# A change to a kernel

A Trainium2 kernel in Tile. Each change is traced through the code before it is run; then its result is given, and at the end why.

## The inputs

From the reference program:

~~~python
D_MODEL = 1024
BATCH = 1
SEQ = 1024
DEPTH = 2
GRID_W = 64
CTX_LEN = 256
EPS = 1e-6
N_MOD = 6
RET_HEADS = 4
RET_DK = 128
RET_DV = 128
RET_CHUNK = 128
ROPE_BASE = 10000.0
FNET_GROUPS = 4
FNET_CH = 128
DN_HEADS = 4
DN_DK = 128
DN_DV = 128
DN_CHUNK = 64
DN_CONV = 3
SGU_GROUPS = 4
SGU_CH = 128
SGU_CHUNK = 128
MOE_GROUPS = 4
MOE_EXP_PER_GROUP = 8
MOE_EXPERTS = MOE_GROUPS * MOE_EXP_PER_GROUP
MOE_TOP_K = 2
MOE_HIDDEN = 512
MOE_BLOCK = 128
RET_QK = RET_HEADS * RET_DK
RET_V = RET_HEADS * RET_DV
FNET_W = FNET_GROUPS * FNET_CH
E_K = RET_QK
E_V = 2 * RET_QK
E_G = 2 * RET_QK + RET_V
E_F = 2 * RET_QK + 2 * RET_V
EVEN_IN = E_F + FNET_W
EVEN_MIX = RET_V + FNET_W
DN_QK = DN_HEADS * DN_DK
DN_V = DN_HEADS * DN_DV
SGU_W = SGU_GROUPS * SGU_CH
O_K = DN_QK
O_V = 2 * DN_QK
O_Z = 2 * DN_QK + DN_V
O_A = O_Z + DN_V
O_U = O_A + 4 * DN_HEADS
O_S = O_U + SGU_W
ODD_IN = O_S + SGU_W
ODD_MIX = DN_V + SGU_W
kernel_name = 'hybrid_prefix_diffusion_block'
F32 = jnp.float32
~~~

The reference program's inputs, by name, type and shape:

~~~text
x: float32 [1, 1024, 1024]
c: float32 [1, 1024]
ctx: float32 [1, 256, 1024]
c_ctx: float32 [1024]
norm1_w: float32 [2, 1024]
norm2_w: float32 [2, 1024]
ada_w: float32 [2, 1024, 6144]
ada_b: float32 [2, 6144]
even_w_in: float32 [1, 1024, 2560]
ret_decay_logit: float32 [1, 2, 4]
ret_gn_w: float32 [1, 512]
even_w_out: float32 [1, 1024, 1024]
odd_w_in: float32 [1, 1024, 3088]
dn_conv_w: float32 [1, 3, 1536]
dn_a_log: float32 [1, 2, 4]
dn_dt_bias: float32 [1, 2, 4]
dn_norm_w: float32 [1, 128]
sgu_w: float32 [1, 4, 128, 128]
sgu_b: float32 [1, 4, 128]
odd_w_out: float32 [1, 1024, 1024]
router_g_w: float32 [2, 1024, 4]
router_g_b: float32 [2, 4]
router_e_w: float32 [2, 1024, 32]
router_e_b: float32 [2, 32]
moe_w_gate: float32 [2, 32, 1024, 512]
moe_w_up: float32 [2, 32, 1024, 512]
moe_w_down: float32 [2, 32, 512, 1024]
final_norm_w: float32 [1024]
~~~

## The kernel

This version passes the check below. Parts that the changes do not touch are left out, as marked.

~~~python
import math
from contextlib import ExitStack
import numpy as np
import concourse.bass as bass
import concourse.tile as tile
from concourse import mybir
F32 = mybir.dt.float32
F32R = mybir.dt.float32r
BF16 = mybir.dt.bfloat16
F16 = mybir.dt.float16
I32 = mybir.dt.int32
AF = mybir.ActivationFunctionType
OP = mybir.AluOpType
AX = mybir.AxisListType
PSUM = bass.MemoryType.PSUM
DRAM = bass.MemoryType.DRAM
P = 128
D = 1024
KD = D // P
NCTX = 256
NLAT = 1024
NTOK = NCTX + NLAT
EPS = 1e-6
BLKS = [(0, 256), (256, 512), (768, 512)]
ORDER1 = [6, 5, 7, 4, 8, 3, 9, 2]
PREP, CHAIN = 3, 2
def host_consts():
    c = {}
    t = np.arange(NLAT)
    inv = np.power(np.float32(10000.0), -(np.arange(32, dtype=np.float32)) / np.float32(32)).astype(np.float32)
    row = (t // 64).astype(np.float32)
    col = (t % 64).astype(np.float32)
    ang = np.concatenate([row[:, None] * inv, col[:, None] * inv], -1).astype(np.float32).astype(np.float64)
    cs, sn = np.cos(ang).T.astype(np.float32), np.sin(ang).T.astype(np.float32)
# ... lines 35 to 68 left out
    tv = [list(range(10)), [n - 2 for n in ORDER1] + [0, 0]]
# ... lines 70 to 72 left out
class Lane:
    def __init__(self, gens, n):
        self.wait, self.live, self.n = list(gens), [], n
    def run(self, times):
        for _ in range(times):
            while self.wait and len(self.live) < self.n:
                self.live.append(self.wait.pop(0))
            if not self.live:
                return
            self.live = [g for g in self.live if (g() if callable(g) else next(g, 0) is None)]
class Emit:
# ... lines 84 to 86 left out
    def copy_act(self, out, in_, scale=1.0):
        self.nc.scalar.activation(out, in_, AF.Copy, scale=scale)
    def rsqrt(self, pool, x, n, name, scale=1.0, eps=EPS):
# ... lines 90 to 95 left out
        v.tensor_scalar(out=xe, in0=x, scalar1=scale, scalar2=eps, op0=OP.mult, op1=OP.add)
# ... lines 97 to 106 left out
    def split(self, pool, raw, shape, name, after=None):
        hi = pool.tile(shape, F32R, name=name + "h", tag=name + "h")
        lo = pool.tile(shape, F32R, name=name + "l", tag=name + "l")
        a = self.nc.scalar.activation(hi, raw, AF.Copy)
        b = self.nc.vector.tensor_tensor(out=lo, in0=raw, in1=hi.bitcast(F32), op=OP.subtract)
# ... lines 112 to 117 left out
        m(ps, lhsT=lh, rhs=rh, start=start, stop=False)
        m(ps, lhsT=lh, rhs=rl, start=False, stop=False)
        m(ps, lhsT=ll, rhs=rh, start=False, stop=stop)
    def run(self, upto=99):
        tc, nc = self.tc, self.nc
        with ExitStack() as st:
            self.cst = st.enter_context(tc.tile_pool(name="cst", bufs=1))
            self.dr = st.enter_context(tc.tile_pool(name="dr", bufs=1, space=DRAM))
            self.rt = st.enter_context(tc.tile_pool(name="rt", bufs=1))
            self.consts()
            self.ada_setup()
            self.xs = [self.t["ctx"][0, 0:128], self.t["ctx"][0, 128:256]] + [self.t["x"][0, i * 128:(i + 1) * 128] for i in range(8)]
            self.rawn = 2112
            self.tags = {"op": ("op", 2), "lg": ("lg", 1)}
            with tc.tile_pool(name="raw", bufs=4, reuse_waits="tile") as self.raw:
                self.layer0_a()
                if upto <= 1:
                    return
                self.layer0_b()
                if upto <= 2:
                    self.nc.sync.dma_start(self.dbg["x1"], self.x1_d)
                    self.nc.sync.dma_start(self.dbg["h2"], self.h2_d)
                    self.nc.sync.dma_start(self.dbg["lgt"], self.lgt)
                    return
                self.layer1_pre()
                self.moe(0, 0, self.layer1_ws)
            self.raw = self.wring
            self.layer1()
            self.moe(1, 2)
            self.wst.close()
    def consts(self):
        nc, t = self.nc, self.t
        self.ident = self.cst.tile([P, P], F32, name="ident")
        nc.sync.dma_start(self.ident, t["k_ident"])
        self.id16 = self.cst.tile([P, P], F16, name="id16")
        nc.vector.tensor_copy(self.id16, self.ident)
        self.one = self.cst.tile([P, 1], F32, name="one1")
        nc.vector.memset(self.one, 1.0)
        self.rq = self.cst.tile([P, 8, 4], F32, name="rq")
        self.idm = self.cst.tile([P, P], F16, name="idm")
        nc.vector.tensor_scalar(out=self.idm, in0=self.ident, scalar1=-4096.0, scalar2=None, op0=OP.mult)
    def ada_setup(self):
        nc, t, c = self.nc, self.t, self.cst
# ... lines 161 to 176 left out
    def ada_steps(self, layer, blk, pool, ps):
        nc, t = self.nc, self.t
        box = {}
        def step(k):
            w = self.raw.tile([P, self.rawn], F32, name="raw", tag="raw")[:, 0:2048]
            nc.sync.dma_start(w, t["ada_w"][layer, k * P:(k + 1) * P, blk * 2048:(blk + 1) * 2048])
            if k == 0:
                acc = box["a"] = ps.tile([P, 512], F32, name="adaps", tag="ada", bufs=1)
                b = pool.tile([4, 512], F32, name="adab", tag="adab", bufs=1)
                nc.sync.dma_start(b, t["ada_b"][layer, blk * 2048:(blk + 1) * 2048].rearrange("(j c) -> j c", j=4))
# ... lines 187 to 202 left out
            S, A, nw = [(self.Sc, self.Ac, self.n1c), (self.S2c, None, None), (None, self.A2c, self.n2c)][blk]
            for i in range(2):
                if S is not None:
                    nc.vector.tensor_copy(col(S[:, layer, i]), tv[:, :, 2 * blk:2 * blk + 2, i])
                if A is not None:
                    j = 2 if blk == 0 else 0
                    nc.vector.scalar_tensor_tensor(out=col(A[:, layer, i]), in0=tv[:, :, j:j + 2, i], scalar=1.0, in1=col(nw[:, layer]), op0=OP.add, op1=OP.mult)
            if blk > 0:
                for j in range(4):
                    c0 = blk * 2048 + j * 512
                    nc.gpsimd.dma_start(self.mods[layer][:, c0:c0 + 512], row[32 * j:32 * j + 2, :])
        return [lambda k=k: step(k) for k in range(KD)]
    def bcast(self, pool, src, name, bufs=None):
# ... lines 216 to 218 left out
    def mod_row(self, layer, which, i):
        return self.mods[layer][which:which + 1, i * D:(i + 1) * D]
    def mod_scale(self, pool, layer, w, which, i, name):
        a = self.bcast(pool, self.mod_row(layer, which, i), name)
# ... lines 223 to 227 left out
    def transpose_in(self, ps, x, xt):
        nc = self.nc
        for half in range(2):
# ... lines 231 to 233 left out
            nc.scalar.activation(xt[:, half * 4:half * 4 + 4, :], tp, AF.Copy)
    def norm_T(self, wk, ps, x):
# ... lines 236 to 239 left out
        r = self.rsqrt(wk, ss, 1, "nr", scale=1.0 / D)
# ... lines 241 to 244 left out
    def modulate(self, layer, i, hT, xt):
# ... lines 246 to 248 left out
        hi, lo = [h[:, :, o:o + P] for h in hT[b]]
        for k in range(KD):
            nc.vector.tensor_scalar(out=xt[:, k], in0=xt[:, k], scalar1=self.Ac[:, layer, w, k:k + 1],
                                    scalar2=self.Sc[:, layer, w, k:k + 1], op0=OP.mult, op1=OP.add)
        nc.scalar.activation(hi, xt, AF.Copy)
# ... lines 254 to 257 left out
    def wpiece(self, pool, W, c0, n=2):
        nc = self.nc
        raw = self.raw.tile([P, self.rawn], F32, name="raw", tag="raw")[:, 0:KD * n * P].rearrange("p (k c) -> p k c", k=KD)
        nc.sync.dma_start(raw, W[:, c0:c0 + n * P].rearrange("(k p) c -> p k c", p=P))
        for m in range(n):
            yield self.split(pool, raw[:, :, m * P:(m + 1) * P], [P, KD, P], "w")
    def layer0_a(self):
# ... lines 265 to 271 left out
        W = t["even_w_in"][0]
        pool = lambda s, **k: s.enter_context(tc.tile_pool(reuse_waits="tile", **k))
        with ExitStack() as st:
            self.hst = ExitStack()
            h01 = pool(self.hst, name="hT", bufs=1)
            self.ada_begin(pool(st, name="ada", bufs=1))
            h2 = pool(st, name="hT2", bufs=1)
            hT = [tuple((h2 if b == 2 else h01).tile([P, KD, n], F32R, name=f"hT{x}{b}") for x in "hl") for b, (t0, n) in enumerate(BLKS)]
            f = lambda a: a.rearrange("p k n -> p (k n)").rearrange("p (i k n) -> p i k n", k=4, n=512)
            h0, h1 = [[f(x) for x in hT[b]] for b in range(2)]
            self.wo_at = {1: [x[:, 0] for x in h0], 0: [x[:, 0] for x in h1], 3: [x[:, 1] for x in h1]}
            wsp = pool(st, name="w", bufs=3)
            sg = pool(st, name="sg", bufs=2)
            ps = pool(st, name="ips", bufs=1, space=PSUM)
            bg = []
            with ExitStack() as s2:
# ... lines 288 to 295 left out
                def wv_half(h):
                    raw = self.raw.tile([P, self.rawn], F32, name="raw", tag="raw")[:, 0:2048].rearrange("p (k c) -> p k c", k=KD)
                    nc.sync.dma_start(raw, W[:, 1024 + h * 256:1280 + h * 256].rearrange("(k p) c -> p k c", p=P))
                    c = slice(h * 256, h * 256 + 256)
                    nc.scalar.activation(wvh[:, :, c], raw, AF.Copy)
                    nc.vector.tensor_tensor(out=wvl[:, :, c], in0=raw, in1=wvh[:, :, c].bitcast(F32), op=OP.subtract)
                xt = {}
                for i, f in enumerate(self.ada_steps(0, 0, sg, ps)):
# ... lines 304 to 308 left out
                self.modulate(0, 0, hT, xt.pop(0))
                wv_half(1)
                xt[2] = self.norm_T(wk, ps, xload(2))
                self.modulate(0, 1, hT, xt.pop(1))
                for blk in ((0, 1), (0, 2), (1, 0), (1, 1), (1, 2)):
                    bg += self.ada_steps(*blk, sg, ps)
                for i in range(10):
                    if i + 3 < 10:
                        xt[i + 3] = self.norm_T(wk, ps, xload(i + 3))
                    if i + 2 < 10:
                        self.modulate(0, i + 2, hT, xt.pop(i + 2))
                    b, o = self.place(i)
                    acc = ps.tile([P, 512], F32, name="acc", tag="acc", bufs=4)
                    for c in (slice(0, 256), slice(256, 512)) if i == 0 else (slice(0, 512),):
                        for k in range(KD):
                            self.mm3(acc[:, c], hT[b][0][:, k, o:o + P], hT[b][1][:, k, o:o + P], wvh[:, k, c], wvl[:, k, c], k == 0, k == KD - 1)
# ... lines 325 to 330 left out
    def inproj0(self, st, hT, W, wsp, sg, ps, bg, pool):
# ... lines 332 to 349 left out
        self.wo, self.wsc = {}, [self.gw[:, h:h + 1] for h in range(4)] + [None] * 4
        units = [(s, b) for s in range(14) for b in range(3)] + [(s, b) for b in range(3) for s in (14, 15)]
        w = {}
        for u, (s, b) in enumerate(units):
            what, ch = seq[s]
            t0, n = BLKS[b]
            if b == 0:
# ... lines 357 to 361 left out
                if what == "q" and ch == 0:
                    ret = self.ret_begin(ps)
                if ch % 2 == 0:
                    pieces = self.wpiece(wsp, W, cols[what] + ch * P)
                w[s] = next(pieces)
                if what == "f":
                    ft[ch] = fp.tile([P, NTOK], F32, name="ft", tag="ft")
            wh, wl = w[s]
            acc = ps.tile([P, 512], F32, name="acc", tag="acc", bufs=4)
            for k in range(KD):
                self.mm3(acc[:, 0:n], wh[:, k, :], wl[:, k, :], hT[b][0][:, k, :], hT[b][1][:, k, :], k == 0, k == KD - 1)
            if what == "f":
                nc.scalar.activation(ft[ch][:, t0:t0 + n], acc[:, 0:n], AF.Copy)
            else:
                self.evac0(what, ch, b, t0, n, acc, sg, rope)
            if bg and (b or s % 2):
                bg.pop(0)()
            if ret:
                ret.pop(0)()
            if s == 15 and b < 2:
                self.wo.update(self.load_wout(None, t["even_w_out"][0], self.wsc, [(1,), (0, 3)][b], self.wo_at))
            if b == 2:
                for f in ch_todo.pop(s, []):
# ... lines 385 to 387 left out
    def evac0(self, what, ch, b, t0, n, acc, sg, rope):
        nc = self.nc
        e = sg.tile([P, 512], F32, name="e", tag="e")
        dst = {"q": self.qT_d, "k": self.kT_d, "g": self.gT_d}[what]
        if what in "qk" and b > 0:
            l0 = t0 - NCTX
            a = sg.tile([P, 512], F32, name="ra", tag="ra", bufs=1)
# ... lines 395 to 398 left out
        else:
            nc.scalar.activation(e[:, 0:n], acc[:, 0:n], AF.Silu if what == "g" else AF.Copy)
        nc.gpsimd.dma_start(dst[ch * P:(ch + 1) * P, t0:t0 + n], e[:, 0:n])
    def fnet(self, g, ft, fp, ps, chcs, tok, tokc):
# ... lines 403 to 408 left out
        for c2 in range(5):
# ... lines 410 to 412 left out
            nc.scalar.activation(ac if c2 == 0 else X[:, 2 * c2 - 2:2 * c2, :], p, AF.Copy)
# ... lines 414 to 416 left out
        A, S = OP.add, OP.subtract
# ... lines 418 to 420 left out
        tt(out=Y[:, 4:8], in0=X[:, 0:4], in1=X[:, 4:8], op=S)
        Z = fp.tile([P, 8, 256], F32, name="fx", tag="fx")
        tt(out=Z[:, 0:2], in0=Y[:, 0:2], in1=Y[:, 2:4], op=A)
        tt(out=Z[:, 2:4], in0=Y[:, 0:2], in1=Y[:, 2:4], op=S)
        tt(out=Z[:, 4, re], in0=Y[:, 4, re], in1=Y[:, 6, im], op=A)
        tt(out=Z[:, 4, im], in0=Y[:, 4, im], in1=Y[:, 6, re], op=S)
        tt(out=Z[:, 6, re], in0=Y[:, 4, re], in1=Y[:, 6, im], op=S)
        tt(out=Z[:, 6, im], in0=Y[:, 4, im], in1=Y[:, 6, re], op=A)
        M = ac
        tt(out=M[:, 0], in0=Y[:, 5], in1=Y[:, 7], op=S)
        tt(out=M[:, 1], in0=Y[:, 5], in1=Y[:, 7], op=A)
        tt(out=Z[:, 5, re], in0=M[:, 0, re], in1=M[:, 1, im], op=A)
        tt(out=Z[:, 5, im], in0=M[:, 0, im], in1=M[:, 1, re], op=S)
        tt(out=Z[:, 7, re], in0=M[:, 1, re], in1=M[:, 0, im], op=A)
        tt(out=Z[:, 7, im], in0=M[:, 1, im], in1=M[:, 0, re], op=S)
        G = fp.tile([P, 8, 256], F32, name="fx", tag="fx")
        tt(out=G[:, 0], in0=Z[:, 0], in1=Z[:, 1], op=A)
        tt(out=G[:, 4], in0=Z[:, 0], in1=Z[:, 1], op=S)
        tt(out=G[:, 2, re], in0=Z[:, 2, re], in1=Z[:, 3, im], op=A)
        tt(out=G[:, 2, im], in0=Z[:, 2, im], in1=Z[:, 3, re], op=S)
        tt(out=G[:, 6, re], in0=Z[:, 2, re], in1=Z[:, 3, im], op=S)
# ... lines 442 to 449 left out
        def tokens():
            yT = fp.tile([P, 8, 256], F32, name="fx", tag="fx").rearrange("p a b -> p (a b)")[:, 0:NTOK]
            for q in range(3):
# ... lines 453 to 462 left out
                nc.scalar.activation(o, p[:, 0:n, :], AF.Copy)
            nc.gpsimd.dma_start(self.yT_d[g * P:(g + 1) * P, :], yT)
        return tokens
    def decay_tables(self, pool, tmp):
# ... lines 467 to 470 left out
        nc.scalar.activation(lg, lg, AF.Exp, scale=-1.0)
# ... lines 472 to 482 left out
        nc.scalar.activation(self.gch, lg, AF.Exp, scale=128.0)
        E = tmp.tile([P, 2, 4, P], F32, name="dtab2")
        for d in range(2):
            v.tensor_scalar(out=self.wfb[:, 4 * d:4 * d + 4], in0=lg[:, 4 * d:4 * d + 4], scalar1=pos[:, d:d + 1], scalar2=None, op0=OP.mult)
            for h in range(4):
                nc.scalar.activation(self.rowd[:, d, h], row1[:, d * P:(d + 1) * P], AF.Exp, scale=lg[:, 4 * d + h:4 * d + h + 1])
                nc.scalar.activation(E[:, d, h], dist, AF.Exp, scale=lg[:, 4 * d + h:4 * d + h + 1])
# ... lines 490 to 494 left out
    def ret_begin(self, ps):
        tc, nc = self.tc, self.nc
        self.b0 = ExitStack()
        b0 = self.b0.enter_context(tc.tile_pool(name="b0", bufs=1, side="right", reuse_waits="tile"))
        self.SB_d = self.dr.tile([10, P, 512], F32, name="SB_d")
        with tc.tile_pool(name="dtp", bufs=1, side="right", reuse_waits="tile") as tmp:
            self.decay_tables(b0, tmp)
        wk = self.wk0 = self.b0.enter_context(tc.tile_pool(name="wk0", bufs=2, side="right", reuse_waits="tile"))
# ... lines 503 to 535 left out
    def layer0_b(self):
        tc, nc, t = self.tc, self.nc, self.t
        pool = lambda s, **k: s.enter_context(tc.tile_pool(reuse_waits="tile", **k))
        with ExitStack() as st:
            b1 = pool(st, name="b1", bufs=1)
# ... lines 541 to 544 left out
            for s in range(12):
                if s < 10:
                    m[s] = self.ret_chunk(wk, ps, s)
                if s == 0:
                    wo = {**self.wo, **self.load_wout(b1, t["even_w_out"][0], self.wsc, (2,))}
                    self.mid_setup(0, b1)
                if 0 < s < 11:
                    o[s - 1] = self.outproj(0, wk, ps, s - 1, *m.pop(s - 1), wo)
                if s > 1:
                    self.router(0, wk, ps, s - 2, *o.pop(s - 2))
                    if s - 2 in (2, 5, 7, 9):
                        self.route_part(ps, *{2: (0, 3, "kv"), 5: (3, 3, "kv"), 7: (6, 2, "kv"), 9: (8, 2, "sc")}[s - 2])
        self.b0.close()
        self.hst.close()
    def load_wout(self, pool, W, scales, qs=(1, 0, 3, 2), at={}):
        nc = self.nc
        wo = {}
        for q in qs:
            nh, kh = divmod(q, 2)
            raw = self.raw.tile([P, self.rawn], F32, name="raw", tag="raw")[:, 0:2048].rearrange("p (k c) -> p k c", k=4)
            nc.sync.dma_start(raw, W[kh * 512:(kh + 1) * 512, nh * 512:(nh + 1) * 512].rearrange("(k p) c -> p k c", p=P))
            hi, lo = at.get(q) or [pool.tile([P, 4, 512], F32R, name=f"wo{x}{q}") for x in "hl"]
            if scales[kh * 4] is None:
                nc.scalar.activation(hi, raw, AF.Copy)
                nc.vector.tensor_tensor(out=lo, in0=raw, in1=hi.bitcast(F32), op=OP.subtract)
            else:
                for k in range(4):
                    s = scales[kh * 4 + k]
                    nc.scalar.activation(hi[:, k], raw[:, k], AF.Copy, scale=s)
                    nc.vector.scalar_tensor_tensor(out=lo[:, k], in0=raw[:, k], scalar=s, in1=hi[:, k].bitcast(F32), op0=OP.mult, op1=OP.subtract)
            wo[nh, kh] = (hi, lo)
        return wo
    def mid_setup(self, layer, b1):
        nc, t = self.nc, self.t
        self.modp = b1
        self.x1_d = self.dr.tile([NTOK, D], F32, name=f"x1_d{layer}")
        self.h2_t0 = 2 * layer
        self.h2_d = self.dr.tile([NTOK - 2 * layer * P, D], F32, name=f"h2_d{layer}")
        self.wr = b1.tile([P, KD, 36], F32, name="wr")
        nc.sync.dma_start(self.wr[:, :, 0:4], t["router_g_w"][layer].rearrange("(k p) c -> p k c", p=P))
        nc.sync.dma_start(self.wr[:, :, 4:36], t["router_e_w"][layer].rearrange("(k p) c -> p k c", p=P))
        self.rb = b1.tile([P, 36], F32, name="rb")
        nc.sync.dma_start(self.rb[:, 0:4], t["router_g_b"][layer:layer + 1, :].to_broadcast([P, 4]))
        nc.sync.dma_start(self.rb[:, 4:36], t["router_e_b"][layer:layer + 1, :].to_broadcast([P, 32]))
        self.route_begin(layer, 2 * layer)
        self.modset = self.rset = None
    def ret_chunk(self, wk, ps, n):
# ... lines 592 to 600 left out
        for d, S in ((0, SF), (1, SB)):
            if S is not None:
# ... lines 603 to 606 left out
        sm = wk.tile([P, 4, P], F32, name="sm", tag="sm", bufs=2)
        v.tensor_tensor(out=sm, in0=sc, in1=self.DS, op=OP.mult)
        o = ps.tile([P, 4, P], F32, name="o", tag="o")
        for h in range(4):
            l = [(qd[:, d, h, :], S[:, h, :]) for d, S in ((0, SF), (1, SB)) if S is not None] + [(sm[:, h, :], vv[:, h, :])]
# ... lines 612 to 623 left out
        y = wk.tile([P, 4, P], F32, name="y", tag="sm", bufs=2)
# ... lines 625 to 631 left out
    def mix_split(self, wk, a, b):
# ... lines 633 to 635 left out
        for j, src in ((4, b), (0, a)):
            nc.scalar.activation(mh[:, j:j + 4], src, AF.Copy)
            nc.vector.tensor_tensor(out=ml[:, j:j + 4], in0=src, in1=mh[:, j:j + 4].bitcast(F32), op=OP.subtract)
        return mh, ml
    def outproj(self, layer, wk, ps, n, mh, ml, wo):
        nc = self.nc
        v = nc.vector
        which = 1 if (layer == 0 and n < 2) else 0
        if self.modset != which:
            self.modset = which
            b1 = self.modp
            self.g1 = self.bcast(b1, self.mod_row(layer, which, 2), "g1")
            self.S2 = self.bcast(b1, self.mod_row(layer, which, 3), "S2")
            n2w = self.bcast(wk, self.t["norm2_w"][layer:layer + 1, :], "h2", bufs=1)
            self.A2 = self.mod_scale(b1, layer, n2w, which, 4, "A2")
        x = wk.tile([P, D], F32, name="x", tag="x", bufs=3)
        nc.sync.dma_start(x, self.xs[n])
        ss = wk.tile([P, 1], F32, name="ss", tag="ss")
        for nh in range(2):
            op = ps.tile([P, 512], F32, name="op", tag=self.tags["op"][0], bufs=self.tags["op"][1])
            for i, k in enumerate((4, 5, 6, 7, 0, 1, 2, 3)):
# ... lines 657 to 663 stand in the diff
        h2 = wk.tile([P, D], F32, name="h2", tag="h2", bufs=1)
        nc.scalar.activation(h2, x, AF.Square, accum_out=ss)
        r = self.rsqrt(wk, ss, 1, "n2", scale=1.0 / D)
        v.scalar_tensor_tensor(out=h2, in0=x, scalar=r, in1=self.A2, op0=OP.mult, op1=OP.mult)
        nc.gpsimd.tensor_tensor(out=h2, in0=h2, in1=self.S2, op=OP.add)
        r0 = (n - self.h2_t0) * P
        nc.gpsimd.dma_start(self.h2_d[r0:r0 + P, :], h2)
        return x, r, which
    def router(self, layer, wk, ps, i, x, r, which):
        nc = self.nc
        v = nc.vector
        if self.rset != which:
            self.rset = which
            self.wra, self.rk = self.wr, self.rb
            if layer == 0:
                self.wra, self.rk = self.modp.tile([P, KD, 36], F32, name="wra"), self.modp.tile([P, 36], F32, name="rk")
            lg = ps.tile([P, 36], F32, name="lgk", tag=self.tags["lg"][0], bufs=self.tags["lg"][1])
            for k in range(KD):
                nc.tensor.matmul(lg, lhsT=self.S2c[:, layer, which, k:k + 1].to_broadcast([P, P]), rhs=self.wr[:, k, :], start=(k == 0), stop=(k == KD - 1))
            v.tensor_tensor(out=self.rk, in0=lg, in1=self.rb, op=OP.add)
            v.tensor_tensor(out=self.wra, in0=self.wr, in1=self.A2c[:, layer, which, :, None].to_broadcast([P, KD, 36]), op=OP.mult)
        xT = wk.tile([P, KD, P], F32, name="h2T", tag="h2T", bufs=1)
        for half in range(2):
# ... lines 687 to 689 left out
            nc.scalar.activation(xT[:, half * 4:half * 4 + 4], tp, AF.Copy)
# ... lines 691 to 694 left out
    def chunk_T(self, pool, src, n, tag, bufs=None):
# ... lines 696 to 698 left out
    def flat(self, pool, src, tag, bufs=None):
# ... lines 700 to 702 left out
    def route_begin(self, layer, t0):
# ... lines 704 to 711 left out
        tv = t["k_tokv"][:, 10 * layer:10 * layer + NT]
# ... lines 713 to 716 left out
    def route_part(self, ps, a, n, tag):
# ... lines 718 to 723 left out
        scr = self.raw.tile([P, self.rawn], F32, name="raw", tag="raw")
        at = [0]
        def sm(*sh):
# ... lines 727 to 729 left out
            assert at[0] <= self.rawn
# ... lines 731 to 737 left out
        iota, tri, ones = sm(P), sm(P), sm(P)
# ... lines 739 to 742 left out
        def first_max(x, k, ds):
            m, e, r, o = sm(n), sm(n, k), sm(n), sm(n, k)
# ... lines 745 to 751 left out
        big, li = sm(n, 4, 8), sm(n, 8)
# ... lines 753 to 755 left out
        l2 = sm(n, 8)
# ... lines 757 to 759 left out
        for o in (o1, o2):
            f = sm(n, 4, 8)
            tt(out=f, in0=bc(og[:, :, :, None], n, 4, 8), in1=bc(o[:, :, None, :], n, 4, 8), op=OP.mult)
            oh.append(f.rearrange("p n g e -> p n (g e)"))
        M, C = sm(n, 32), sm(n + 1, 32)
# ... lines 765 to 780 left out
        ov = sm(2, n, 32)
        for k in range(2):
            tt(out=ov[:, k], in0=oh[k], in1=bc(self.tokg[:, tl, k, 0:1], n, 32), op=OP.mult)
        Bs = [sm(P) for _ in range(2 if n == 1 else 3)]
# ... lines 785 to 802 left out
        d, sg, e2, w1 = sm(n, 4), sm(n), sm(n), sm(n)
# ... lines 804 to 807 left out
        red(out=sg, in_=d, op=OP.add, axis=AX.X)
        v.reciprocal(sg, sg)
        ts(out=w1, in0=e2, scalar1=1.0, scalar2=None, op0=OP.add)
        v.reciprocal(w1, w1)
        tt(out=self.tokg[:, tl, 0, 1], in0=w1, in1=sg, op=OP.mult)
# ... lines 813 to 820 left out
    def route_end(self, wk, xp, ps):
# ... lines 822 to 827 left out
        def sm(*sh, dt=F32):
            n[0] += 1
            return xp.tile([P, *sh], dt, name=f"v{n[0]}")
        self.ovi, self.ovl, self.osi, self.ogi = sm(32, dt=I32), sm(2, 20), sm(20, dt=I32), sm(20, dt=I32)
        self.iota = sm(P)
        nc.sync.dma_start(self.iota, self.t["k_iota"])
        nb, ni = sm(32), sm(32, dt=I32)
# ... lines 835 to 839 left out
        cu = [sm(32), sm(32)]
# ... lines 841 to 849 left out
        ej, bj, ob = sm(20), sm(20), sm(20)
# ... lines 851 to 860 left out
        yield
        kb, ki, kr = sm(2 * NT), sm(2 * NT, dt=I32), sm(2 * NT)
# ... lines 863 to 870 left out
        ind = sm(g, 2, 20)
        for q in range(4):
            yield
# ... lines 874 to 891 left out
    def moe(self, layer, t0, tail=None):
# ... lines 893 to 896 left out
        WG, WU, WD = t["moe_w_gate"][layer], t["moe_w_up"][layer], t["moe_w_down"][layer]
        h2 = self.h2_d
        self.y2_d = self.dr.tile([2 * NR, D], F32, name=f"y2_d{layer}")
        with ExitStack() as st:
# ... lines 901 to 913 left out
            nw = [0]
            def load(src):
                nw[0] += 1
                if nw[0] <= NW:
                    w = mw.tile([P, 2048], F32, name="mx", tag="mx", bufs=NW)
                elif nw[0] % 3:
                    w = self.raw.tile([P, self.rawn], F32, name="raw", tag="raw")[:, 0:2048]
# ... lines 921 to 935 left out
            def parts(w):
                for k in range(0, 4, 2):
                    hi, lo = self.split(ms, w[:, k:k + 2], [P, 2, 512], "mw", head.pop() if head else None)
                    for j in range(2):
                        yield k + j, hi[:, j], lo[:, j]
            def rows_T(x):
                xh = wk.tile([P, KD, P], F32R, name="xTh", tag="xTh")
                xl = wk.tile([P, KD, P], F32R, name="xTl", tag="xTl")
                for h in range(2):
# ... lines 945 to 947 left out
                    nc.scalar.activation(xh[:, h * 4:h * 4 + 4], tp, AF.Copy)
# ... lines 949 to 970 left out
            def down(aT, w, gate):
                y = wk.tile([P, D], F32, name="ye", tag="ye", bufs=NY)
                for h in range(2):
# ... lines 974 to 976 left out
                    self.moe_act = nc.scalar.activation(y[:, h * 512:(h + 1) * 512], acc, AF.Copy, scale=gate)
# ... lines 978 to 980 left out
            def ahead(n):
                while todo and len(have) < n:
                    have.append(load(todo.pop(0)))
            def first(e):
                ahead(10)
                w = [have.pop(0) for _ in range(6)]
# ... lines 987 to 1009 left out
    def moe_rest(self, wk, xp, xe, load, halves, gather, scatter, rows_T, gate_up, act, act_T, down):
# ... lines 1011 to 1022 left out
        with ExitStack() as st:
# ... lines 1024 to 1038 left out
    def layer1_pre(self):
        self.wst = ExitStack()
        self.wring = self.wst.enter_context(self.tc.tile_pool(name="wring", bufs=4, side="right", reuse_waits="tile"))
    def layer1_ws(self):
        nc = self.nc
        W = self.t["odd_w_in"][0]
        self.ws = []
        for cols in ([(2576, 264)], [(2840, 248), (2048, 16)]):
            raw = self.raw.tile([P, 2112], F32, name="raw", tag="raw")
            r3 = raw.rearrange("p (k c) -> p k c", k=KD)
# ... lines 1049 to 1052 left out
            hi, lo = [self.wring.tile([P, 2112], F32R, name="wr" + x, tag="raw") for x in "hl"]
            self.after(nc.scalar.activation(hi, raw, AF.Copy), self.moe_act)
            nc.vector.tensor_tensor(out=lo, in0=raw, in1=hi.bitcast(F32), op=OP.subtract)
            self.ws.append([w.rearrange("p (k c) -> p k c", k=KD) for w in (hi, lo)])
    def layer1(self):
# ... lines 1058 to 1068 left out
        self.v_d = dr.tile([NTOK, 512], F32, name="v1_d")
        self.kx_d = dr.tile([10, P, 1024], F32, name="kx_d")
        self.row_d = dr.tile([80, P], F32, name="row_d")
        self.E_d = dr.tile([20, P, 512], F32, name="E_d")
        self.U_d = dr.tile([20, P, 512], F32, name="U_d")
        pool = lambda s, **k: s.enter_context(tc.tile_pool(reuse_waits="tile", **k))
# ... lines 1075 to 1081 stand in the diff
            wo_at = {q: [f(x, q % 2) for x in hT[1 if q < 2 else 2]] for q in range(4)}
            ps = pool(s1, name="ips1", bufs=1, space=PSUM)
            with ExitStack() as st:
                raw = pool(st, name="raw1", bufs=2)
                cp = pool(st, name="cp1", bufs=1)
                sg = pool(st, name="sg1", bufs=2)
                self.abt = cp.tile([P, 10, 16], F32, name="abt")
                with ExitStack() as s2:
                    wk = pool(s2, name="nx1", bufs=2)
                    for i in range(10):
                        xn = self.combine(wk, i)
                        xt = xn.rearrange("p (k c) -> p k c", k=KD)
# ... lines 1094 to 1126 stand in the diff
        x = wk.tile([P, D], F32, name="x", tag="x", bufs=3)
        y = wk.tile([P, 2, D], F32, name="y2", tag="y2")
        r0 = i * P
        nc.sync.dma_start(y, self.y2_d[2 * r0:2 * r0 + 2 * P, :].rearrange("(p k) d -> p k d", k=2))
        if i in (0, 2):
            self.G2 = self.bcast(wk, self.mod_row(0, 1 if i < 2 else 0, 5), "G2")
# ... lines 1133 to 1141 left out
        r = self.rsqrt(wk, ss, 1, "nr", scale=1.0 / D)
        nc.scalar.activation(xn, x, AF.Copy, scale=r)
        return xn
    def inproj_s(self, sg, ps, i, hT):
# ... lines 1146 to 1148 left out
        if i == 1:
            acc = ps.tile([P, 512], F32, name="acc", tag="acc", bufs=3)
            w = self.ws[1]
            for k in range(KD):
                self.mm3(acc[0:16, 0:256], w[0][:, k, 248:264], w[1][:, k, 248:264], hT[0][0][:, k, :], hT[0][1][:, k, :], k == 0, k == KD - 1)
            ac = sg.tile([16, 256], F32, name="ac", tag="e")
            nc.scalar.activation(ac, acc[0:16, 0:256], AF.Copy)
# ... lines 1156 to 1161 left out
        s = sg.tile([P, 512], F32, name="s", tag="e")
        for half, w in enumerate(self.ws):
            acc = ps.tile([P, 512], F32, name="acc", tag="acc", bufs=3)
            for k in range(KD):
                self.mm3(acc[:, 0:264], hT[b][0][:, k, o:o + P], hT[b][1][:, k, o:o + P], w[0][:, k, :], w[1][:, k, :], k == 0, k == KD - 1)
# ... lines 1167 to 1171 left out
    def sgu(self, sg, ps, i, wsT, sb):
        nc = self.nc
        v = nc.vector
        s = self.flat(sg, self.s_d[i * P:(i + 1) * P, :], "e")
        s6 = sg.tile([P, 4, 6], F32, name="s6", tag="s6")
        mv = sg.tile([P, 4, 2], F32, name="mv", tag="mv")
        for g in range(4):
            v.bn_stats(out=s6[:, g, :], in_=s[:, g, :])
            v.bn_aggr(out=mv[:, g, :], in_=s6[:, g, :])
        r = self.rsqrt(sg, mv[:, :, 1], 4, "sr")
        for g in range(4):
            v.tensor_scalar(out=s[:, g, :], in0=s[:, g, :], scalar1=mv[:, g, 0:1], scalar2=r[:, g:g + 1], op0=OP.subtract, op1=OP.mult)
        tp = ps.tile([P, 4, P], F32, name="tp", tag="tp", bufs=2)
        for g in range(4):
# ... lines 1186 to 1192 stand in the diff
        cw = cp.tile([P, 12, 3], F32, name="cw")
        for j in range(3):
# ... lines 1195 to 1201 stand in the diff
        nc.sync.dma_start(lf, t["k_lvl"])
        v.tensor_copy(self.lv0, lf[:, 0:256].rearrange("p (d c) -> p d c", d=2))
        v.tensor_copy(self.lvc, lf[:, 256:1024].rearrange("p (l d c) -> p l d c", l=6, d=2))
        wsT = cp.tile([P, 4, P], F32, name="wsT")
        wsr = sg.tile([P, 4, P], F32, name="e", tag="e")
        nc.sync.dma_start(wsr, t["sgu_w"][0].rearrange("g p q -> p g q"))
# ... lines 1208 to 1210 left out
        nc.scalar.activation(wsT, tp, AF.Copy)
        sb = cp.tile([P, 4, P], F32, name="sb")
        nc.sync.dma_start(sb, t["sgu_b"].rearrange("a g p -> a (g p)").to_broadcast([P, 512]).rearrange("q (g p) -> q g p", g=4))
        self.dn_gates(cp, gp, ps)
        order = (0, 1, 9, 2, 8, 3, 7, 4, 6, 5)
        decay = Lane([lambda n=n: self.dn_decay(dp, n) for n in order], 1)
        def pieces():
            for c0 in (512, 1024, 0, 1536, 2064):
                for ch in range(4):
                    r = raw.tile([P, KD, P], F32, name="raw1", tag="raw1")
                    nc.sync.dma_start(r, W[:, c0 + ch * P:c0 + ch * P + P].rearrange("(k p) c -> p k c", p=P))
                    w = self.wring.tile([P, 2112], F32R, name="wr", tag="raw")[:, 0:2048].rearrange("p (s k c) -> p s k c", s=2, k=KD)
                    nc.scalar.activation(w[:, 0], r, AF.Copy)
                    v.tensor_tensor(out=w[:, 1], in0=r, in1=w[:, 0].bitcast(F32), op=OP.subtract)
                    yield w
        it = pieces()
        w = {}
        names = [(what, ch) for what in "kvqzu" for ch in range(4)]
        units = [(s, b) for s in range(18) for b in range(3) if b or s < 8] + [(s, b) for b in (1, 2) for s in (18, 19)]
        prep = None
        for s, b in units:
            if s not in w:
                w[s] = next(it)
            what, ch = names[s]
            conv = {"k": 4, "v": 8, "q": 0}.get(what)
            if (what, ch, b) == ("v", 0, 0):
                gst.close()
                pp = pool(pst, name="pp1", bufs=1)
# ... lines 1239 to 1251 stand in the diff
                self.mm3(acc[:, 0:n], w[s][:, 0, k, :], w[s][:, 1, k, :], hT[b][0][:, k, :], hT[b][1][:, k, :], k == 0, k == KD - 1)
            if conv is None:
                e = sg.tile([P, 512], F32, name="e", tag="e")
                nc.scalar.activation(e, acc, AF.Silu if what == "z" else AF.Gelu)
                nc.gpsimd.dma_start((self.zT_d if what == "z" else self.uT_d)[ch * P:(ch + 1) * P, t0:t0 + n], e)
            else:
                self.conv1(sg, ps, what, ch, b, n, conv, cw, acc)
            if what == "k":
                decay.run(1)
            elif what in "vq":
# ... lines 1262 to 1272 stand in the diff
        L = NCTX if b == 0 else NLAT
        if b < 2:
            self.xr = sg.tile([P, NLAT + 2], F32, name="xr", tag="xr")
            v.memset(self.xr[:, 0:1], 0.0)
            v.memset(self.xr[:, L + 1:L + 2], 0.0)
        xr = self.xr
        o = 1 + (512 if b == 2 else 0)
        nc.scalar.activation(xr[:, o:o + n], acc[:, 0:n], AF.Copy)
        if b == 1:
# ... lines 1282 to 1288 stand in the diff
        g0 = 0 if b == 0 else NCTX
        if what == "v":
            for j in range(0, L // P, 4):
                m = min(4, L // P - j)
                tp = ps.tile([P, 4, P], F32, name="tp", tag="tp", bufs=2)
                for q in range(m):
                    nc.tensor.transpose(tp[:, q, :], y[:, (j + q) * P:(j + q + 1) * P], self.ident)
                e = sg.tile([P, 4, P], F32, name="e", tag="e")
                nc.scalar.activation(e[:, 0:m], tp[:, 0:m], AF.Copy)
                t0 = g0 + j * P
                nc.gpsimd.dma_start(self.v_d[t0:t0 + m * P, ch * P:(ch + 1) * P].rearrange("(m p) c -> p m c", p=P), e[:, 0:m])
        else:
            nc.gpsimd.dma_start((self.kT_d if what == "k" else self.qT_d)[ch * P:(ch + 1) * P, g0:g0 + L], y)
        if what == "q":
            nc.scalar.activation(xr[:, 0:L], y, AF.Square)
            p = ps.tile([P, 8], F32, name="qn", tag="tp", bufs=2)
            for m in range(8):
                nc.tensor.matmul(p[:, m:m + 1], lhsT=xr[:, m * P:(m + 1) * P], rhs=self.one, start=True, stop=True)
            v.tensor_copy(self.rq[:, :, ch], p)
            if ch == 3:
                rq = self.rq.rearrange("p m h -> p (m h)")
                v.tensor_copy(rq, self.rsqrt(sg, rq, 32, "qr"))
    def dn_gates(self, cp, gp, ps):
# ... lines 1312 to 1327 left out
        self.beta, self.G, self.eg, self.et, self.el, self.neg = [T(n, rt) for n in ("dbeta", "dG", "deg", "det", "del", "dneg")]
# ... lines 1329 to 1333 left out
        nc.scalar.activation(u, u, AF.Exp, scale=-1.0)
        nc.scalar.activation(self.beta, self.abt[:, :, 8:16], AF.Exp, scale=-1.0)
# ... lines 1336 to 1339 left out
        v.tensor_scalar(out=self.beta, in0=self.beta, scalar1=1.0, scalar2=None, op0=OP.add)
        v.reciprocal(self.beta, self.beta)
# ... lines 1342 to 1374 left out
    def dn_prep(self, pp, ps, n):
        nc = self.nc
        v = nc.vector
        b4 = lambda a: a[:, :, None].to_broadcast([P, 4, P])
# ... lines 1379 to 1388 left out
        v.tensor_tensor(out=kx[:, 1], in0=tp, in1=b4(r), op=OP.mult)
        yield
# ... lines 1391 to 1393 left out
        nc.scalar.activation(kx[:, 0], tp, AF.Copy)
        nc.gpsimd.dma_start(self.kx_d[n], kx.rearrange("p s h c -> p (s h c)"))
        kk = ps.tile([P, 4, P], F32, name="kk", tag="tp", bufs=2)
        for h in range(4):
            nc.tensor.matmul(kk[:, h, :], lhsT=kx[:, 0, h, :], rhs=kx[:, 0, h, :], start=True, stop=True)
        yield
# ... lines 1400 to 1408 stand in the diff
            v.tensor_tensor(out=U[d], in0=A[d], in1=m4(self.lv0[:, 1 - d, :]), op=OP.mult)
        yield
        for d in range(2):
            tq = ps.tile([P, 4, P], F16, name="tq", tag=("c1", "o")[d])
            for h in range(4):
                nc.tensor.transpose(tq[:, h, :], U[d][:, h, :], self.id16)
            nc.scalar.activation(T[d], tq, AF.Copy)
        for l in range(1, 7):
            yield
# ... lines 1418 to 1424 left out
            for d in range(2):
# ... lines 1426 to 1432 left out
                nc.scalar.activation(self.half(T[d], l, d), blk(tu[:, 0]), AF.Copy)
                nc.scalar.activation(Uc, blk(tu[:, 1]), AF.Copy)
        yield
        Rh, Rl, Wd = {}, {}, {}
        for d in range(2):
# ... lines 1438 to 1443 left out
            nc.scalar.activation(Rh[d], p, AF.Copy, scale=-1.0)
            v.scalar_tensor_tensor(out=Rl[d], in0=p, scalar=-1.0, in1=Rh[d], op0=OP.mult, op1=OP.subtract)
        yield
        for d in range(2):
# ... lines 1448 to 1450 left out
            nc.scalar.activation(Wd[d], p, AF.Copy, scale=1.0 / 4096)
        yield
# ... lines 1453 to 1461 left out
    def dn_chunk(self, wk, ps, n, d, S, j):
# ... lines 1463 to 1466 left out
        b4 = lambda a: a[:, :, None].to_broadcast([P, 4, P])
# ... lines 1468 to 1476 left out
        if j > 0:
            p = ps.tile([P, 4, P], F32, name="ks", tag=f"c{d}")
            for h in range(4):
                nc.tensor.matmul(p[:, h, :], lhsT=kx[:, 0, h, :], rhs=S[:, h, :], start=True, stop=True)
            for h in range(4):
                stt(out=vv[:, h, :], in0=p[:, h, :], scalar=col(self.neg, h), in1=vv[:, h, :], op0=OP.mult, op1=OP.add)
        if j < 9:
            nc.gpsimd.tensor_tensor(out=kx[:, 1], in0=kx[:, 1], in1=b4(self.et[:, n, ds_]), op=OP.mult)
        yield
# ... lines 1486 to 1489 left out
        v.tensor_tensor(out=vn, in0=p, in1=b4(self.beta[:, n, ds_]), op=OP.mult)
        if lat:
# ... lines 1492 to 1496 left out
            for h in range(4):
                nc.tensor.matmul(qs[:, h, :], lhsT=qT[:, h, :], rhs=S[:, h, :], start=True, stop=True)
        yield
        if j < 9:
# ... lines 1501 to 1503 left out
            if j == 0:
                v.tensor_copy(S, p)
            else:
                for h in range(4):
                    stt(out=S[:, h, :], in0=S[:, h, :], scalar=col(self.el, h), in1=p[:, h, :], op0=OP.mult, op1=OP.add)
        if lat:
# ... lines 1510 to 1513 left out
            if first:
                self.OF[n] = self.ofp.tile([P, 4, P], F32, name=f"OF{n}")
                nc.scalar.activation(self.OF[n], o, AF.Copy)
# ... lines 1517 to 1521 left out
    def dn_out(self, wk, ps, n):
        nc = self.nc
        v = nc.vector
        m = n - 2
        b4 = lambda a: a[:, :, None].to_broadcast([P, 4, P])
        o = self.OF[n]
        zT = self.chunk_T(wk, self.zT_d, n, "zT")
        uT = self.chunk_T(wk, self.uT_d, n, "uT")
        gs = self.chunk_T(wk, self.gsT_d, n, "gs")
        nc.gpsimd.tensor_tensor(out=uT, in0=uT, in1=gs, op=OP.mult)
        ss, rho = [wk.tile([P, 4], F32, name=x, tag=x) for x in ("oss", "rho")]
        sq = wk.tile([P, 4, P], F32, name="sq", tag="sm", bufs=2)
        nc.scalar.activation(sq, o, AF.Square)
        v.tensor_reduce(out=ss, in_=sq, op=OP.add, axis=AX.X)
        sc = float(np.float32(128.0) ** np.float32(-0.5))
        v.tensor_scalar(out=rho, in0=self.rq[:, m, :], scalar1=sc, scalar2=None, op0=OP.mult)
        v.tensor_tensor(out=ss, in0=ss, in1=rho, op=OP.mult)
        v.tensor_tensor(out=ss, in0=ss, in1=rho, op=OP.mult)
        r = self.rsqrt(wk, ss, 4, "qr", scale=1.0 / 128)
        v.tensor_tensor(out=rho, in0=rho, in1=r, op=OP.mult)
        v.tensor_tensor(out=o, in0=o, in1=b4(rho), op=OP.mult)
        tp = ps.tile([P, 4, P], F32, name="tp", tag="tp", bufs=2)
        for h in range(4):
            nc.tensor.transpose(tp[:, h, :], o[:, h, :], self.ident)
        v.tensor_tensor(out=zT, in0=tp, in1=zT, op=OP.mult)
        return self.mix_split(wk, zT, uT)
# ... lines 1548 to 1560 left out
    def final(self, wk):
        nc = self.nc
        v = nc.vector
        for i, x in enumerate(self.fx):
            y = self.raw.tile([P, self.rawn], F32, name="raw", tag="raw")[:, 0:2048].rearrange("p (a d) -> p a d", a=2)
# ... lines 1566 to 1571 left out
            r = self.rsqrt(wk, ss, 1, "nr", scale=1.0 / D)
            v.scalar_tensor_tensor(out=x, in0=x, scalar=r, in1=self.fw, op0=OP.mult, op1=OP.mult)
            nc.scalar.dma_start(self.out[0, i * P:(i + 1) * P, :], x)
_INS = ["x", "c", "ctx", "c_ctx", "norm1_w", "norm2_w", "ada_w", "ada_b", "even_w_in", "ret_decay_logit", "ret_gn_w",
        "even_w_out", "odd_w_in", "dn_conv_w", "dn_a_log", "dn_dt_bias", "dn_norm_w", "sgu_w", "sgu_b", "odd_w_out",
        "router_g_w", "router_g_b", "router_e_w", "router_e_b", "moe_w_gate", "moe_w_up", "moe_w_down", "final_norm_w"]
def kernel(**inputs):
# ... lines 1579 to 1591 left out
    with tile.TileContext(nc) as tc:
        Emit(tc, t, out).run()
    r = _run(nc, [arrays], core_ids=[0])
    return r.results[0]["out_0"]
~~~

## The check

Each version is built for the chip and then run in the instruction-level simulator with its race detector on. The run must end, and the outputs must be finite and agree with the reference within bounds. A version can fail by a data race, a semaphore race, a deadlock, NaN or inf, wrong values, a read of memory that it has not written, or a refusal by the build. The simulator fills memory that was never written with NaN and refuses most reads of bytes that still belong to an earlier tile. Tile gives a tile its slot at its first write; tiles of one tag take their slots in the order in which the code first writes them, while other ready work may be reordered; a deadlock over slots is found when the kernel is built. The race detector takes semaphore waits and drains, with what follows from them, as order. Queue order serves between TensorE's matmuls and transposes, except in the row-tile case below; on another engine it does not order a compute instruction's write after an earlier compute instruction's read, whatever the distance. It also counts as data races, when nothing orders them, two engines on one PSUM bank and 32-partition quadrant, reads included; two matmuls from different row tiles of one tiling mode into one bank and quadrant; and two Pool instructions in which different Q7 cores both read or both write the same 16 partitions, the cores being counted from each operand's start partition. A wait on an engine's compute instruction covers its earlier compute instructions. Most reads of SBUF or PSUM bytes last written under another tensor's name are refused, padding included.

## Change 1, to the kernel above

~~~diff
--- before.py
+++ after.py
@@ -657,7 +657,7 @@
                 wh, wl = wo[nh, k // 4]
                 self.mm3(op, mh[:, k, :], ml[:, k, :], wh[:, k % 4, :], wl[:, k % 4, :], i == 0, i == KD - 1)
             c = slice(nh * 512, nh * 512 + 512)
-            y = wk.tile([P, 512], F32, name="yg", tag="sm", bufs=2)
+            y = (wk if layer == 0 else self.co).tile([P, 512], F32, name="yg", tag="sm", bufs=2)
             v.tensor_tensor(out=y, in0=op, in1=self.g1[:, c], op=OP.mult)
             nc.gpsimd.tensor_tensor(out=x[:, c], in0=y, in1=x[:, c], op=OP.add)
         nc.gpsimd.dma_start(self.x1_d[n * P:(n + 1) * P, :], x)
@@ -1075,7 +1075,7 @@
         self.tags = {"op": ("acc", 3), "lg": ("acc", 3)}
         with ExitStack() as s1:
             h12 = pool(s1, name="hU", bufs=1)
-            h0st, ofst = ExitStack(), ExitStack()
+            h0st, ckst = ExitStack(), ExitStack()
             h0 = pool(h0st, name="hU0", bufs=1, side="right")
             hT = [tuple((h12 if b else h0).tile([P, KD, n], F32R, name=f"hU{x}{b}") for x in "hl") for b, (t0, n) in enumerate(BLKS)]
             f = lambda a, i: a.rearrange("p k n -> p (k n)").rearrange("p (i k n) -> p i k n", k=4, n=512)[:, i]
@@ -1094,33 +1094,37 @@
                         self.transpose_in(ps, xn, xt)
                         self.modulate(1, i, hT, xt)
                         self.inproj_s(sg, ps, i, hT)
-                self.inproj1(hT, raw, cp, sg, ps, pool, h0st, ofst)
+                self.inproj1(hT, raw, cp, sg, ps, pool, h0st, ckst, wo_at)
             b1 = pool(s1, name="c1", bufs=1)
             wk = pool(s1, name="cw", bufs=1)
-            nw = b1.tile([P, 1], F32, name="dnw")
-            nc.sync.dma_start(nw, t["dn_norm_w"].rearrange("a p -> p a"))
             self.mid_setup(1, b1)
-            wo = self.load_wout(b1, t["odd_w_out"][0], [nw] * 4 + [None] * 4, (1, 0, 3, 2), wo_at)
-            mm, hh = {}, {}
+            self.wo.update(self.load_wout(None, t["odd_w_out"][0], self.wsc, (3, 2), wo_at))
+            mm, hh = self.mm, {}
             for i in range(10):
-                if i < 8:
-                    mm[i] = self.dn_out(wk, ps, ORDER1[i])
+                if 0 < i < 8:
+                    while self.steps < 7 + i // 2:
+                        self.chain.run(1)
+                    mm[i] = self.dn_out(self.co, ps, ORDER1[i])
                 if 0 < i < 9:
-                    hh[i - 1] = self.outproj(1, wk, ps, ORDER1[i - 1], *mm.pop(i - 1), wo)
+                    hh[i - 1] = self.outproj(1, wk, ps, ORDER1[i - 1], *mm.pop(i - 1), self.wo)
                 if i > 1:
                     self.router(1, wk, ps, i - 2, *hh.pop(i - 2))
                     if i - 2 in (2, 5, 7):
                         self.route_part(ps, *{2: (0, 3, "c0"), 5: (3, 3, "c0"), 7: (6, 2, "c1")}[i - 2])
-            ofst.close()
+            ckst.close()
     def delta_chain(self, ck, ps):
-        S = [self.ofp.tile([P, 4, P], F32, name=f"S{d}") for d in range(2)]
+        S = [ck.tile([P, 4, P], F32, name=f"S{d}", bufs=1) for d in range(2)]
         self.OF = {}
         o0, o1 = list(range(10)), [1, 0] + list(range(9, 1, -1))
         for j in range(10):
+            self.steps = j
             gens = [self.dn_chunk(ck, ps, o[j], d, S[d], j) for d, o in enumerate((o0, o1))]
             while gens:
                 gens = [g for g in gens if next(g, 0) is None]
-                yield
+                if gens:
+                    yield
+            self.steps = j + 1
+            yield
     def combine(self, wk, i):
         nc = self.nc
         v = nc.vector
@@ -1186,7 +1190,7 @@
             nc.tensor.matmul(tp[:, g, :], lhsT=s[:, g, :], rhs=wsT[:, g, :], start=True, stop=True)
         v.tensor_tensor(out=s, in0=tp, in1=sb, op=OP.add)
         nc.gpsimd.dma_start(self.gsT_d.rearrange("(g p) t -> p g t", p=P)[:, :, i * P:(i + 1) * P], s)
-    def inproj1(self, hT, raw, cp, sg, ps, pool, h0st, ofst):
+    def inproj1(self, hT, raw, cp, sg, ps, pool, h0st, ckst, wo_at):
         tc, nc, t = self.tc, self.nc, self.t
         v = nc.vector
         W = t["odd_w_in"][0]
@@ -1195,7 +1199,10 @@
             nc.sync.dma_start(cw[:, :, j], t["dn_conv_w"][0, j:j + 1, :].rearrange("a (b p) -> p (a b)", p=P))
         self.lv0 = cp.tile([P, 2, P], BF16, name="lv0")
         self.lvc = cp.tile([P, 6, 2, 64], BF16, name="lvc")
-        pst, gst, ckst = ExitStack(), ExitStack(), ExitStack()
+        pst, gst = ExitStack(), ExitStack()
+        nw = self.cst.tile([P, 1], F32, name="dnw")
+        nc.sync.dma_start(nw, t["dn_norm_w"].rearrange("a p -> p a"))
+        self.wo, self.wsc = {}, [nw] * 4 + [None] * 4
         gp = pool(gst, name="gp", bufs=1)
         dp = pool(gst, name="dp", bufs=3)
         lf = dp.tile([P, 1024], F32, name="lvf", tag="dec")
@@ -1239,13 +1246,15 @@
                 self.dn_prep_begin(pp)
                 prep = Lane([self.dn_prep(pp, ps, n) for n in order], 2)
                 sgu = Lane([lambda n=n: self.sgu(sg, ps, n, wsT, sb) for n in range(2, 10)], 1)
-            if (what, ch) == ("z", 0) and b == 1:
+            if (what, ch, b) == ("q", 0, 1):
+                h0st.close()
+                ck = pool(ckst, name="ck", bufs=2, side="right")
+                self.chain = Lane([self.delta_chain(ck, ps)], 1)
+            if (what, ch, b) == ("z", 0, 1):
                 prep.run(999)
                 pst.close()
-                h0st.close()
-                self.ofp = pool(ofst, name="of", bufs=1, side="right")
-                ck = pool(ckst, name="ck", bufs=4, side="right")
-                chain = Lane([self.delta_chain(ck, ps)], 1)
+                self.ofp = pool(ckst, name="of", bufs=1, side="right")
+                self.co = pool(ckst, name="co", bufs=1, side="right")
             t0, n = BLKS[b]
             acc = ps.tile([P, 512], F32, name="acc", tag="acc", bufs=3)
             for k in range(KD):
@@ -1262,11 +1271,16 @@
                 prep.run(PREP)
                 if b == 1:
                     sgu.run(1)
+                if what == "q" and ch > 0 and b:
+                    self.chain.run(1)
+                    assert self.steps < 2 or b == 2
             else:
-                chain.run(CHAIN)
-        for lane in (sgu, chain):
-            lane.run(999)
-        ckst.close()
+                self.chain.run(CHAIN)
+            if s == 19:
+                self.wo.update(self.load_wout(None, t["odd_w_out"][0], self.wsc, [(1,), (0,)][b - 1], wo_at))
+            if s == 18 and b == 2:
+                sgu.run(999)
+                self.mm = {0: self.dn_out(self.co, ps, ORDER1[0])}
     def conv1(self, sg, ps, what, ch, b, n, conv, cw, acc):
         nc = self.nc
         v = nc.vector
@@ -1282,7 +1296,7 @@
             return
         y = sg.tile([P, NLAT], F32, name="cy", tag="cy", bufs=1)[:, 0:L]
         c = conv + ch
-        v.tensor_scalar(out=y, in0=xr[:, 1:L + 1], scalar1=cw[:, c, 1:2], scalar2=None, op0=OP.mult)
+        nc.scalar.activation(y, xr[:, 1:L + 1], AF.Copy, scale=cw[:, c, 1:2])
         v.scalar_tensor_tensor(out=y, in0=xr[:, 0:L], scalar=cw[:, c, 0:1], in1=y, op0=OP.mult, op1=OP.add)
         v.scalar_tensor_tensor(out=y, in0=xr[:, 2:L + 2], scalar=cw[:, c, 2:3], in1=y, op0=OP.mult, op1=OP.add)
         nc.scalar.activation(y, y, AF.Silu)
@@ -1400,9 +1414,9 @@
         A, Al, T, U = {}, {}, {}, {}
         for d in range(2):
             AT = self.flat(pp, self.E_d[2 * n + d], "E1", bufs=3)
+            nc.gpsimd.tensor_tensor(out=AT, in0=AT, in1=b4(self.beta[:, n, 4 * d:4 * d + 4]), op=OP.mult)
             A[d], Al[d], T[d], U[d] = [pp.tile([P, 4, P], F16, name=f"{x}16{d}", tag=f"{x}16{d}", bufs=2) for x in ("A", "L", "T", "U")]
-            for h in range(4):
-                v.scalar_tensor_tensor(out=AT[:, h, :], in0=kk[:, h, :], scalar=self.beta[:, n, 4 * d + h:4 * d + h + 1], in1=AT[:, h, :], op0=OP.mult, op1=OP.mult)
+            v.tensor_tensor(out=AT, in0=kk, in1=AT, op=OP.mult)
             nc.gpsimd.affine_select(out=AT, in_=AT, pattern=[[0, 4], [1, P]], base=0, channel_multiplier=-1, compare_op=OP.not_equal, fill=1.0)
             nc.scalar.activation(A[d], AT, AF.Copy, scale=4096.0)
             v.scalar_tensor_tensor(out=Al[d], in0=AT, scalar=4096.0, in1=A[d], op0=OP.mult, op1=OP.subtract)
~~~

### Trace

1. The hunks, in order.
 - outproj: `yg` comes from `self.co` on layer 1, tag `sm`, bufs 2.
 - layer1: `ofst` becomes `ckst`; `inproj1` gets `wo_at`; `nw` leaves `c1`; weight quarters 3 and 2 load there; `dn_out` runs for i = 1..7 only, behind a `self.steps` loop.
 - delta_chain: S moves to `ck` (bufs 1); `steps` is counted; the last yield of a step moves.
 - inproj1: `nw` goes into `cst`; `ck` (bufs 2, right) opens at ("q",0,1); `of` and `co` open at ("z",0,1); the chain runs during q; quarters 1 and 0 load at s = 19; `dn_out` for `ORDER1[0]` runs at s = 18, b = 2.
 - conv1: the middle tap moves to ScalarE with a per-partition scale.
 - dn_prep: Pool multiplies AT by beta, then one VectorE product with `kk`.

2. The unit order matters to most hunks. `names` gives s = 0-3 k, 4-7 v, 8-11 q, 12-15 z, 16-19 u. `units` has b = 0 only for s < 8, and its tail is (18,1), (19,1), (18,2), (19,2). So s = 18 is u channel 2 and s = 19 is u channel 3.

3. Does `h0st.close()` at (8,1) free live data? `hU0` holds `hT[0]`, read by block 0 only, whose last unit is (7,0), since `if b or s < 8`. `inproj_s` for i = 0, 1 ran earlier. The right side then holds `wring`, `ck`, `of`, `co`, and `ckst` closes the last three in reverse. The stack order holds. The contents of `ck` are largely left out, so no space total can be formed.

4. Chain against prep. `prep.run(PREP)` gives 3 rounds per v or q unit. The printed yields of `dn_prep` number 12, so about 13 calls end a pair. At (9,1), units v (12), q0 (2) and q1 (1) have given 45 rounds: three pairs, covering chunks 0, 1, 9, 2, 8, 3. The chain's j = 0 and j = 1 read only chunks 0 and 1, written earlier in the code.

5. The assertion. `dn_chunk` prints two yields, hence three calls if the omitted lines hold none. A step then costs three chain runs: two `yield`s under `if gens:` and one after `self.steps = j + 1`. Six runs fall in q channels 1-3. After the fifth, at (11,1), `steps` is 1; after the sixth, at (11,2), it is 2 with b = 2. `assert self.steps < 2 or b == 2` holds. Extra yields would only make `steps` smaller.

6. Does any chain step need `self.ofp` before it exists? Steps 0 and 1 are context chunks; `OF` is made under `if lat`. j = 2 starts at z, after `self.ofp = pool(...)`. `prep.run(999)` precedes `pst.close()`. This order closes the question. The PSUM tags `c0`, `c1` and `o` are shared with `dn_prep`, whose printed tiles on `c1` and `o` are written and copied within one generator section.

7. Readiness of OF. `o0` meets chunk n at j = n; `o1` meets 9, 8, 7, 6, 5, 4, 3, 2 at j = 2..9. Chunk 6 is complete after j = 6, needing steps 7; chunk 5 also 7; chunks 7 and 4 need 8; 8 and 3 need 9; 9 and 2 need 10. The loop asks 7 + i//2: i = 1 gives 7, i = 2 and 3 give 8, i = 4 and 5 give 9, i = 6 and 7 give 10. All match. At (18,2) the chain has had 6 + 15·2 = 36 runs, beyond seven steps at three runs each.

8. Weight quarters. At (19,1) quarter 1 writes `hT[1]` slices (`hT[1 if q < 2 else 2]`); block 1's last matmul is in that very unit, emitted before. Quarter 0 follows at (19,2), also in `hT[1]`. Quarters 3 and 2 take `hT[2]` after the loop. The raw tiles take `wring` slots from w[16] and then w[17], finished by then; w[18] and w[19] stay. `wsc` gives None for quarter 1 and `nw` for quarter 0, and `nw` is filled by its DMA early in `inproj1`. Nothing is lost here.

9. The moved `dn_out`. The code is `if s == 18 and b == 2: sgu.run(999); self.mm = {0: self.dn_out(self.co, ps, ORDER1[0])}`. `ORDER1[0]` is 6. Its inputs are `OF[6]`, `zT_d`, `uT_d`, `gsT_d`, `rq`. Who writes each before this point?
 - `OF[6]`: complete, by step 7.
 - `gsT_d`: all chunks, by `sgu.run(999)` in the line before.
 - `zT_d`: s = 12..15 with both blocks, done.
 - `rq`: done in q.
 - `uT_d`: `nc.gpsimd.dma_start((self.zT_d if what == "z" else self.uT_d)[ch * P:(ch + 1) * P, t0:t0 + n], e)`, one channel and block per unit.

10. Which columns of `uT_d` does chunk 6 need? Chunk 6 is tokens 768 to 895. `BLKS` is (0,256), (256,512), (768,512), so block 1 covers chunks 2-5 and block 2 covers 6-9. Channel 3 of block 2 is written by unit (19,2), one unit after (18,2). `chunk_T` has its body left out, but `dn_out` passes the same global n for `zT_d` and `uT_d`, uses `m = n - 2` separately for `rq`, and multiplies a four-channel `uT` with `gs`. So rows 384-511, columns 768-895 are read before any line has written them.

11. Could dependency tracking save this? Tile orders a read after earlier writes in code order. The (19,2) write comes later in the code, so it gets ordered behind this read, not before it. This makes no race; it fixes the stale read on every schedule. In the earlier code `dn_out` ran after the whole unit loop, so this removed ordering is what had covered it. No line printed gives the region other contents first.

12. Consequence: partitions of `uT` get bytes never written, the Pool product with `gs` takes them, and `mix_split` passes them to `outproj`. They are NaN by the fill rule, so the output would be spoiled as well.

13. Remaining hunks. In conv1, ScalarE takes a [128,1] scale pointer, which the Trainium skill's ScalarE page allows; xr and y are in SBUF. In dn_prep, Pool reads AT and beta in SBUF only, with no PSUM operand, and VectorE then reads just one PSUM input, `kk`, within the limit on the PSUM page. The product is the same up to rounding. `yg` in `co` has the same 2048 bytes as `sq` under `sm`. These close.

14. Weighing: the only fault found is certain and independent of schedule: `uT_d` channel 3, block 2 is read at (18,2) before (19,2) writes it. The label lies between an unwritten read and the NaN it brings; the read comes first. The version is forecast to fail by that read.

Verdict before the run: it reads memory that it has not written, or goes out of bounds (chance of passing: 4 in 100).

### Result

The version produced NaN or inf.

~~~text
NonfiniteError: uT1_d_12438 has 16384 nan elements, 25%
~~~

## Trying a fix

Step 10 found this fault. The message's `uT1_d_12438` is likely the DRAM tile behind `uT_d`; 16384 elements are 128 rows times 128 columns, and 25% is one channel of four: channel 3, unwritten until (19,2). The read must follow that write.

~~~diff
--- before.py
+++ after.py
@@ -1279,5 +1279,5 @@
             if s == 19:
                 self.wo.update(self.load_wout(None, t["odd_w_out"][0], self.wsc, [(1,), (0,)][b - 1], wo_at))
-            if s == 18 and b == 2:
+            if s == 19 and b == 2:
                 sgu.run(999)
                 self.mm = {0: self.dn_out(self.co, ps, ORDER1[0])}
~~~

Unit (19,2) is the last, and its `uT_d` store stands above this block, so all four channels precede the read in code order. `sgu.run(999)` still precedes `dn_out`, the chain is no less advanced, and `self.mm` still exists before the output loop. No tile or byte is added. The remaining risk is a race in the moved chain that the NaN had hidden; the build itself already went through once. Chance of passing: 87 in 100.

The patched version passed the check.

The run confirms that with `if s == 19 and b == 2:` the outputs are finite and within bounds; the patched version was not run on a chip. The patch cures the fault, since the read of chunk 6 now follows the store of (19,2) in code order. It gives up only the place of `dn_out` ahead of that last unit. `sgu.run(999)` finds nothing left to do in either place, since the eight `sgu.run(1)` calls in the v and q units with b = 1 have already emptied its lane of eight. The link from `uT1_d` to `uT_d` rests on a left-out line. The change's other hunks passed together, but none was tested alone.

## Why change 1 failed

The rule that decides the case is the check's own: memory never written holds NaN. Tile's tracking orders a read only after writes that stand earlier in the code, so it could not bring the later store forward. Before the change every `dn_out` followed the whole unit loop, and that position alone protected the read. By the code, a chip would be harmed too: the DMA would fetch whatever those DRAM bytes held, so the product would be wrong.

The trace in hindsight. The forecast was right on the cause. Steps 9 to 11 decided it, and they hold: they listed the writers of the `dn_out` inputs and placed the missing store one unit after the read. Step 14 and the verdict were false on the label: the result is classed as NaN or inf, not as a read of unwritten memory. The message still names the source of the NaN, a region of 65536 elements, which is four channels of one chunk, and not a later product or the output. Step 10 rested on the left-out body of `chunk_T`; the share in the message and the pass of the patched version bear its reading out. The yield counts in steps 4 and 5 assumed that the omitted lines hold none, and no run tested them.

To carry over. When a consumer is moved into the loop that produces its inputs, list for each tensor that it reads, in DRAM or on the chip, the loop unit that writes the last part it needs, and check that this write precedes the read in code order.
